# A change to a kernel

A Trainium2 kernel in Tile. Each change is traced through the code before it is run; then its result is given, and at the end why.

## The inputs

From the reference program:

~~~python
D_MODEL = 1024
BATCH = 1
SEQ = 256
DEPTH = 2
HEAD_DIM = 64
N_Q_HEADS = 8
N_KV_HEADS = 2
Q_PER_KV = N_Q_HEADS // N_KV_HEADS
ATTN_WIDTH = N_Q_HEADS * HEAD_DIM
KV_WIDTH = N_KV_HEADS * HEAD_DIM
N_BRANCH = 3
SSM_WIDTH = D_MODEL - ATTN_WIDTH
SSM_GROUP = 16
N_SSM_GROUPS = SSM_WIDTH // SSM_GROUP
SSM_STATE = 64
MIX_WIDTH = ATTN_WIDTH + SSM_WIDTH
PROJ_WIDTH = ATTN_WIDTH + 6 * KV_WIDTH + N_BRANCH * N_Q_HEADS + SSM_WIDTH
CMP_LEN = 32
CMP_STRIDE = 16
SLC_LEN = 64
N_SEL = 16
WINDOW = 512
Q_BLOCK = 128
DT_MIN = 1e-3
DT_MAX = 1e-1
D_FF = 2816
N_EXPERTS = 8
TOP_K = 2
N_DENSE = (DEPTH + 1) // 2
N_MOE = DEPTH // 2
DEEPNORM_ALPHA = (2.0 * DEPTH) ** 0.25
DEEPNORM_BETA = (8.0 * DEPTH) ** -0.25
LN_EPS = 1e-5
RMS_EPS = 1e-6
kernel_name = 'hybrid_nsa_s5_moe_deepnorm_block'
~~~

The reference program's inputs, by name, type and shape:

~~~text
x: float32 [1, 256, 1024]
c: float32 [1, 1024]
w_in: float32 [2, 1024, 1816]
cmp_pos_k: float32 [2, 32, 64]
cmp_pos_v: float32 [2, 32, 64]
cmp_w1_k: float32 [2, 32, 64, 64]
cmp_w2_k: float32 [2, 64, 64]
cmp_w1_v: float32 [2, 32, 64, 64]
cmp_w2_v: float32 [2, 64, 64]
ssm_a_re: float32 [2, 32, 64]
ssm_a_im: float32 [2, 32, 64]
ssm_log_dt: float32 [2, 32]
ssm_b_re: float32 [2, 32, 64, 16]
ssm_b_im: float32 [2, 32, 64, 16]
ssm_c_re: float32 [2, 32, 16, 64]
ssm_c_im: float32 [2, 32, 16, 64]
ssm_d: float32 [2, 32, 16]
ssm_w_glu: float32 [2, 512, 512]
norm_attn: float32 [2, 512]
norm_ssm: float32 [2, 512]
w_out: float32 [2, 1024, 1024]
ada_w: float32 [2, 1024, 6144]
ada_b: float32 [2, 6144]
ln_g: float32 [2, 2, 1024]
ln_b: float32 [2, 2, 1024]
ffn_w_gate: float32 [1, 1024, 2816]
ffn_w_up: float32 [1, 1024, 2816]
ffn_w_down: float32 [1, 2816, 1024]
moe_router: float32 [1, 1024, 8]
moe_w_gate: float32 [1, 8, 1024, 2816]
moe_w_up: float32 [1, 8, 1024, 2816]
moe_w_down: float32 [1, 8, 2816, 1024]
~~~

## The kernel

This version passes the check below. Parts that the changes do not touch are left out, as marked.

~~~python
import math
from contextlib import ExitStack
import concourse.bass as bass
import concourse.tile as tile
from concourse import mybir
from concourse.masks import make_identity
F32 = mybir.dt.float32
F32R = mybir.dt.float32r
BF = mybir.dt.bfloat16
I32 = mybir.dt.int32
U32 = mybir.dt.uint32
AF = mybir.ActivationFunctionType
OP = mybir.AluOpType
AX = mybir.AxisListType
PSUM = bass.MemoryType.PSUM
D = 1024
KT = 8
SEQ = 256
NT = 2
DEPTH = 2
ALPHA = (2.0 * DEPTH) ** 0.25
D_FF = 2816
NB = D_FF // 256
NEXP = 8
LN_EPS = 1e-5
RMS_EPS = 1e-6
NEG = -1.0e30
# ... lines 28 to 33 stand in the diff
    ([(7, 256), (0, 192), (1, 128)], [(6, 64), (5, 64), (4, 64), (3, 64), (2, 64)], (0, 80, 40)),
    ([(7, 256), (0, 256), (1, 256), (2, 192), (3, 128), (4, 128), (5, 128), (6, 128)], [], (0,) * 8),
]
NHL = 5
TURN = 6
START = 1
ASIDE = 30
SOON = 3
# ... lines 42 to 47 stand in the diff
        self.free_at = dict.fromkeys(names, -10)
    def take(self, names=None):
        for n in names or self.names:
            if self.free_at[n] is not None and self.now() >= self.free_at[n]:
                self.free_at[n] = None
                return n
    def free(self, n):
        self.free_at[n] = self.now() + self.rest
class Turns:
    def __init__(self, names):
        self.names = iter(names)
    def take(self):
        return next(self.names)
    def free(self, n):
        pass
class Room:
    def __init__(self, n=10 ** 9):
        self.n = n
    def take(self, n=1):
        if self.n < n:
            return False
        self.n -= n
        return True
    def free(self, n=1):
        self.n += n
class Trunk:
    def __init__(self, tc, ctx, io):
        self.tc, self.nc, self.ctx, self.io = tc, tc.nc, ctx, io
        self.cp = ctx.enter_context(tc.tile_pool(name="const", bufs=1))
        self.rawp = ctx.enter_context(tc.tile_pool(name="raw", bufs=4))
        self.act = ctx.enter_context(tc.tile_pool(name="act", bufs=1))
        self.ps = ctx.enter_context(tc.tile_pool(name="ps", bufs=1, space=PSUM))
        self.unit = 0
        self.aside = 0
    def bank(self, tag="B"):
        return self.ps.tile([128, 512], F32, tag=tag, name="bank" + tag, bufs={"A": 2, "B": 3, "C": 2, "D": 1}[tag])
# ... lines 84 to 87 left out
        for view, src in pieces:
# ... lines 89 to 95 left out
    def split(self, src, dst_view=None, m=512, into=None, engine=None):
        nc = self.nc
        H, L = into or (self.mx.tile([128, self.wide], F32R, tag=n, name=n, bufs=self.nhl)[:, :m] for n in "HL")
        if dst_view is None and len(src.shape) == 3:
            src = src.rearrange("p a n -> p (a n)")
# ... lines 101 to 106 left out
        self.parts = i, (engine or nc.vector).tensor_sub(Lv, src, Hv.bitcast(F32))
# ... lines 108 to 112 left out
        self.last = mm(out, ll, rh, start=False, stop=stop)
# ... lines 114 to 118 left out
    def consts(self):
        nc, cp = self.nc, self.cp
        self.ident = cp.tile([128, 128], F32, name="ident")
# ... lines 122 to 139 left out
        for tt in range(NT):
# ... lines 141 to 144 left out
        nc.vector.tensor_reduce(self.bm, self.ident.rearrange("p (h n) -> p h n", h=8),
                                axis=AX.X, op=OP.add)
    def params(self):
        nc, cp, io = self.nc, self.cp, self.io
# ... lines 149 to 173 left out
        pt = self.bank("C")
# ... lines 175 to 178 left out
        nc.scalar.activation(th, cc, AF.Tanh, scale=0.5)
# ... lines 180 to 183 left out
        pt = self.bank("C")
# ... lines 185 to 210 left out
        pt = self.bank("C")
# ... lines 212 to 220 left out
        pt = self.bank("D")
# ... lines 222 to 236 left out
    def ada_v(self, l, units):
        nc = self.nc
        for u in units:
            t = self.raw().rearrange("p (k n) -> p k n", k=KT)
            nc.sync.dma_start(t, self.io["ada_w"][l][:, 256 * u:256 * u + 256].rearrange("(k p) n -> p k n", p=128))
            acc = self.mx.tile([128, 256], F32, tag="asb", name="acc", bufs=1)
# ... lines 243 to 257 left out
        for hf in range(2):
# ... lines 259 to 268 left out
        for hf in range(2):
# ... lines 270 to 283 left out
    def ab_cols(self, l, i):
# ... lines 285 to 290 left out
        A = self.act.tile([128, 8], F32, tag="colA", name="colA", bufs=2)
        B = self.act.tile([128, 8], F32, tag="colB", name="colB", bufs=2)
# ... lines 293 to 296 left out
    def modulate(self, z, A, B, keep=None, behind=False):
        nc = self.nc
        if keep is None:
            HL = self.act.tile([128, 2, KT, SEQ], F32R, tag="hHL", name="hHL")
            H, L = HL[:, 0], HL[:, 1]
        halves = [self.parts] if behind else []
        for k2 in range(KT // 2):
# ... lines 304 to 310 left out
            for a in range(2):
                k = 2 * k2 + a
                src = pt[:, 256 * a:256 * a + 256]
# ... lines 314 to 334 left out
    def residual_norm(self, x, banks, grow):
        nc = self.nc
        st = [self.act.tile([128, 2, 6], F32, tag="st", name="st", bufs=2) for _ in range(NT)]
        for tt, hf in ((0, 0), (1, 0), (0, 1), (1, 1)):
            xs = x[:, tt, 512 * hf:512 * hf + 512]
# ... lines 340 to 353 left out
    def normalize(self, x, st, aside=0):
        nc = self.nc
        for tt in range(NT):
            xs = x[:, tt, :]
# ... lines 358 to 364 left out
        self.aside = aside
    def gain_bias(self, x, g, b):
        nc = self.nc
        for tt in range(NT):
# ... lines 369 to 373 left out
    def open_mix(self, mx):
        nc = self.nc
        self.mx = mx
        self.nt2 = 5
        self.wide, self.nhl = 512, 4
        t1, t2, t3 = self.early_tiles(F32, F32)
# ... lines 380 to 394 left out
    def t2(self, shape, dt=F32):
        return self.mx.tile(shape, dt, tag="t2", name="t2", bufs=self.nt2)
    def e2(self, shape, dt=F32):
        return self.mx.tile(shape, dt, tag="e2", name="e2", bufs=2)
# ... lines 399 to 413 left out
        nc, cp = self.nc, self.cp
        v = nc.vector
        tmp = [self.mx.tile([128, 224], F32, tag="t2", name="t2", bufs=5) for _ in range(5)]
# ... lines 417 to 494 left out
        return self.mx.tile(shape, F32, tag="sl", name="sl", bufs=3)
# ... lines 496 to 507 left out
        ident4 = self.ident.rearrange("p (s e h) -> p s e h", s=4, e=2)
        pt = self.bank(tag)
# ... lines 510 to 524 left out
        Xs = [self.mx.tile([128, 4, 2, 128], F32, tag="S%d" % i, name="X", bufs=1) for i in range(2)]
        for X in Xs:
# ... lines 527 to 584 left out
        for hf, e in enumerate((self.nc.gpsimd, self.nc.vector)):
# ... lines 586 to 607 left out
    def proj_T(self, raw, hH, hL, heads=False, pre=()):
        out = self.bank()
        for k2 in range(4):
            if not heads:
                H, L = pre[k2] if k2 < len(pre) else self.split(raw[:, 2 * k2:2 * k2 + 2, :])
# ... lines 613 to 616 left out
            for a in range(2):
                k = 2 * k2 + a
                H, L = hl[a]
# ... lines 620 to 624 left out
    def ssm_scan(self, l, uT):
        nc, mx = self.nc, self.mx
        v, g = nc.vector, nc.gpsimd
        mm = nc.tensor.matmul
        U = mx.tile([128, 16, 64], F32, tag="U", name="U", bufs=1)
# ... lines 630 to 682 left out
        xs = []
# ... lines 684 to 727 left out
        nc.scalar.activation(b, b, AF.Tanh, scale=GELU_C)
        nc.vector.scalar_tensor_tensor(out, b, 1.0, x, op0=OP.add, op1=OP.mult)
    def ssm_glu(self, l, raw, g2, gH, gL, oH, oL):
# ... lines 731 to 734 left out
        for i, k in enumerate((0, 2, 1, 3)):
            H, L = self.split(w[:, k, :])
# ... lines 737 to 754 left out
        self.nc.scalar.activation(H, src, AF.Identity, scale=col)
        self.nc.vector.scalar_tensor_tensor(L, src, col, H.bitcast(F32), op0=OP.mult, op1=OP.subtract)
# ... lines 757 to 766 left out
        nc.gpsimd.tensor_tensor(a, a, self.mhalf.to_broadcast([128, ss.shape[1]]), op=OP.pow)
        return a
    def compress(self, l, kvb, w1r, w2, hd):
        nc, mx = self.nc, self.mx
# ... lines 771 to 776 left out
        for x in range(2):
# ... lines 778 to 783 left out
            pos = self.pcol[l][:, 16 * x:16 * x + 16]
# ... lines 785 to 815 left out
        nc, mx = self.nc, self.mx
        v = nc.vector
        pt = self.bank("A")
# ... lines 819 to 822 left out
        pt = self.bank("A")
        for tt in range(NT):
# ... lines 825 to 829 left out
        v.tensor_reduce(mr, s, axis=AX.X, op=OP.max)
# ... lines 831 to 834 left out
        v.tensor_reduce(den, s, axis=AX.X, op=OP.add)
# ... lines 836 to 838 left out
        for tt in range(NT):
# ... lines 840 to 842 left out
        pt = self.bank("A")
        for tt in range(NT):
# ... lines 845 to 849 left out
        nc, mx = self.nc, self.mx
# ... lines 851 to 853 left out
        for tt in range(NT):
# ... lines 855 to 901 left out
    def mixer(self, l, x, after=None):
        nc, mx, io = self.nc, self.mx, self.io
        v = nc.vector
        w_in = io["w_in"][l].rearrange("(k p) n -> p k n", p=128)
        A, B = self.ab_cols(l, 0)
# ... lines 907 to 911 left out
        done = [0]
# ... lines 913 to 957 left out
        for k2 in range(4):
            H, L = self.split(t[:, 2 * k2:2 * k2 + 2, :])
# ... lines 960 to 965 left out
        for tt in range(NT):
# ... lines 967 to 969 left out
        H, L = self.split(t, lambda z: z.rearrange("p (k n) -> p k n", k=KT), KT * 24)
# ... lines 971 to 977 left out
        for tt in range(NT):
# ... lines 979 to 1002 left out
        for hf in range(2):
# ... lines 1004 to 1014 left out
        for hf in range(2):
# ... lines 1016 to 1020 left out
        for hf in range(2):
# ... lines 1022 to 1029 left out
    def out_proj(self, t, oH, oL, tag, last=False):
# ... lines 1031 to 1034 left out
        hl = {}
        for k, tt in order:
# ... lines 1037 to 1041 left out
    def ffn(self, l, x, fillers, after):
        nc, io = self.nc, self.io
        A, B = self.ab_cols(l, 1)
# ... lines 1045 to 1048 left out
        def up(b):
# ... lines 1050 to 1057 left out
            aa = self.mx.tile([128, 2, 2, SEQ], F32R, tag="uT" if b % 2 else "U", name="aHL", bufs=1)
# ... lines 1059 to 1062 left out
        def down(bs):
            t, hl = {}, {}
# ... lines 1065 to 1088 left out
    def open_moe(self, mo):
        self.mx = mo
        self.nt2 = 3
        self.wide, self.nhl = 1024, NHL
        self.unit = 0
        raw = [self.raw() for _ in range(4)]
        H, L, r = self.early_tiles(F32R, F32)
        self.hl = [H[:, 1024 * i:1024 * i + 1024] for i in range(5)], [L[:, 1024 * i:1024 * i + 1024] for i in range(4)]
        e = [r[:, 0:2048], r[:, 2048:4096]]
        self.ring = [e[0], raw[0], e[1], *raw[1:], mo.tile([128, 2048], F32, name="ring")]
        c = self.act.tile([128, 4, KT, 128], F32R, tag="hHL", name="xg")
        d = mo.tile([128, 2, KT, 128], F32R, name="xg2")
        self.chunks = [c[:, i] for i in range(4)] + [d[:, i] for i in range(2)]
        self.abuf = [mo.tile([128, 384], F32, name="ab%d" % i) for i in range(NB)]
    def moe_consts(self):
        nc, cp = self.nc, self.cp
        self.iota = cp.tile([128, 256], F32, name="iota")
        nc.gpsimd.iota(self.iota, pattern=[[1, 256]], base=0, channel_multiplier=0,
                       allow_small_or_imprecise_dtypes=True)
        self.onesb = cp.tile([128, 128], BF, name="onesb")
        nc.vector.memset(self.onesb, 1.0)
# ... lines 1110 to 1115 stand in the diff
        for i, plan in enumerate(PLANS[:-1]):
            for place, cap in plan[0] + plan[1]:
                nc.vector.memset(self.caps[:, i, place:place + 1], 8.0 * cap + 7.5)
    def route(self, x, l):
        nc, mx = self.nc, self.mx
# ... lines 1121 to 1123 left out
        self.mA, self.mB = self.ab_cols(l, 1)
        h = [t[:, 0:SEQ] for t in self.abuf[:KT]]
        self.modulate(x, self.mA, self.mB, keep=h)
        pt = self.bank("A")
# ... lines 1128 to 1139 left out
        for tt in range(NT):
# ... lines 1141 to 1149 left out
        pt = self.bank()
        for tt in range(NT):
            nc.tensor.matmul(pt[:, 16:24], self.onesb, M[:, tt, :], start=(tt == 0), stop=(tt == 1))
        for tt in range(NT):
# ... lines 1154 to 1157 left out
        pos = self.pos_e = small([128, NT, 8], "pos")
# ... lines 1159 to 1162 left out
        key = small([128, 8], "key")
        v.scalar_tensor_tensor(key, pt[:, 16:24], 8.0, iota8, op0=OP.mult, op1=OP.subtract)
        v.tensor_scalar(key, key, 7.0, None, op0=OP.add)
# ... lines 1166 to 1175 left out
        v.tensor_tensor(ok, sk.unsqueeze(1).to_broadcast([128, npl, 8]), self.caps, op=OP.is_le)
        fit = small([128, npl], "fit")
        v.tensor_reduce(fit, ok, axis=AX.X, op=OP.min)
# ... lines 1179 to 1191 left out
        gate = small([128, NT, 8], "gate")
# ... lines 1193 to 1200 left out
        self.pos = small([128, NT, 8], "posS")
        self.gate = small([128, NT, 8], "gateS")
        for src, dst in ((pos, self.pos), (gate, self.gate)):
# ... lines 1204 to 1227 left out
    def gather(self, wanted, xH, xL, out, pos=None, banks=None, t2=None, backs=None):
        nc, mx = self.nc, self.mx
        v = nc.vector
        banks, t2, backs = banks or Banks(), t2 or Room(), backs or Room()
        sel = mx.tile([128, NT, 256], F32R, tag="sel", name="sel", bufs=1)
        n = 0
        tiles = []
        for place, o, w, ch in wanted:
# ... lines 1236 to 1244 left out
        for k2 in range(KT // 2):
# ... lines 1246 to 1261 left out
            for a in range(2):
                k = 2 * k2 + a
                src = pt[:, 256 * a:256 * a + n]
                A, B = self.mA[:, k:k + 1], self.mB[:, k:k + 1]
# ... lines 1266 to 1283 left out
        for s, w, ch in tiles:
# ... lines 1285 to 1288 left out
            pt = self.bank(bn)
            for tt in range(NT):
                for r in range(128 // w):
                    nc.tensor.matmul(pt[w * r:w * r + w, 128 * tt:128 * tt + 128],
                                     sel[:, tt, s:s + w].bitcast(F32), self.ident, start=True, stop=True)
            yield
            t = mx.tile([128, SEQ], F32R, tag="selT", name="selT", bufs=8)
# ... lines 1296 to 1301 stand in the diff
        mm(o, xs[0], wL, start=False, stop=last and w == 64)
        if w == 128:
            mm(o, xs[1], wH, start=False, stop=last)
    def glu(self, tiles, gu, ab, banks, t2):
        nc = self.nc
        v = nc.vector
        gs = {}
        for n, ((w, _, _), g, o) in enumerate(zip(tiles, gu, ab)):
            if w == 128:
                nc.scalar.activation(o[:, 0:256], g[:, 0:256], AF.Silu)
            else:
                while not t2.take():
                    yield
                gs[n] = self.t2([128, 512])
                nc.scalar.activation(gs[n], g, AF.Copy)
        yield "read"
        for (w, _, _), g, o in zip(tiles, gu, ab):
            if w == 128:
                v.tensor_mul(o[:, 0:256], o[:, 0:256], g[:, 256:512])
        for n, z in gs.items():
            w, o = tiles[n][0], ab[n]
            while not (bn := banks.take()):
                yield
            pt = self.bank(bn)
            for i in range(4):
                nc.tensor.transpose(pt[:, 128 * i:128 * i + 128], z[:, 128 * i:128 * i + 128], self.ident)
            yield
            p4 = pt.rearrange("p (i r n) -> p i r n", i=4, r=2)
            z4 = z[:, 0:256].rearrange("p (i n) -> p i n", i=4)
            v.tensor_copy(z4, p4[:, :, 0])
            v.tensor_add(z4, z4, p4[:, :, 1])
            banks.free(bn)
            yield
            nc.scalar.activation(o[:, 0:128], z[:, 0:128], AF.Silu)
            yield
            v.tensor_mul(o[:, 0:128], o[:, 0:128], z[:, 128:256])
            t2.free()
        yield
        for (w, _, _), o in zip(tiles, ab):
            if w == 128:
                while not (bn := banks.take()):
                    yield
                pt = self.bank(bn)[:, 0:256]
                for i in range(2):
                    nc.tensor.transpose(pt[:, 128 * i:128 * i + 128], o[:, 128 * i:128 * i + 128], self.ident)
                yield
                nc.scalar.activation(o[:, 0:256], pt, AF.Copy)
                banks.free(bn)
        yield
    def turn(self, tiles, ab, out, rooms, engine):
        nc = self.nc
        for (w, _, _), o in zip(tiles, ab):
# ... lines 1354 to 1360 stand in the diff
            engine.tensor_sub(av[:, 1], src, av[:, 0].bitcast(F32))
            out.append(aa)
    def empty(self, Y, gr, out):
        for n, y in enumerate(Y):
            for hf in range(2):
                t = self.mx.tile([128, 512], F32, tag="yy", name="yy", bufs=4)
                self.nc.scalar.activation(t, y[hf], AF.Copy)
# ... lines 1368 to 1370 left out
    def scatter(self, place, tiles, ys, acc, banks):
        nc = self.nc
        v = nc.vector
        last = len(tiles) - 1
        for qr in range(4):
# ... lines 1376 to 1378 left out
            for n, (_, _, sT) in enumerate(tiles):
# ... lines 1380 to 1390 left out
                for tt in range(NT):
                    for i in range(2):
                        nc.tensor.matmul(pt[:, 256 * tt:256 * tt + 256], sT[:, 128 * tt:128 * tt + 128], HL[:, i],
                                         start=(n + tt + i == 0), stop=(n == last and tt == NT - 1 and i == 1))
            yield
            for tt in range(NT):
                gc = self.gate[:, tt, place:place + 1]
# ... lines 1398 to 1416 stand in the diff
                    nc.tensor.matmul(z[tt, hf], sT[:, 128 * tt:128 * tt + 128].bitcast(F32), ys[hf, n],
                                     start=(n == 0), stop=(n == len(tiles) - 1))
        mom = []
        for tt in range(NT):
            for hf in range(2):
                a = acc[:, tt, half[hf]]
                v.scalar_tensor_tensor(a, z[tt, hf], self.gate[:, tt, place:place + 1], a, op0=OP.mult, op1=OP.add)
            for hf in range(2):
                v.bn_stats(st[tt][:, hf, :], acc[:, tt, half[hf]])
            mom.append(self.moments(st[tt]))
        mean, rs = mom[1]
        nm = act.tile([128, 1], F32, tag="nm", name="nm")
        p.tensor_tensor(nm, mean, rs, op=OP.mult)
        p.tensor_scalar(nm, nm, -1.0, None, op0=OP.mult)
        xs = acc[:, 1, half[1]]
        nc.scalar.activation(xs, xs, AF.Identity, bias=nm, scale=rs)
        p.tensor_mul(xs, xs, g[:, half[1]])
        p.tensor_add(xs, xs, bb[:, half[1]])
        for tt, hf in ((0, 0), (0, 1), (1, 0)):
            xs = acc[:, tt, half[hf]]
            mean, rs = mom[tt]
            v.scalar_tensor_tensor(xs, xs, mean, g[:, half[hf]], op0=OP.subtract, op1=OP.mult)
            v.scalar_tensor_tensor(xs, xs, rs, bb[:, half[hf]], op0=OP.mult, op1=OP.add)
            nc.sync.dma_start(out[0, 128 * tt:128 * tt + 128, half[hf]], xs)
        nc.sync.dma_start(out[0, 128:256, half[1]], acc[:, 1, half[1]])
    def experts(self, plan, who, xH, xL, got, acc, pre, gr, aside, end):
# ... lines 1443 to 1452 stand in the diff
                self.units, self.aa, self.reads = {}, [], []
# ... lines 1454 to 1460 stand in the diff
            if cap > 192:
                uu, dd = ([Op(k, q, b, tags) for b in range(NB)] for k, tags in (("u", "BB"), ("d", "CA")))
                for b in range(NB + 1):
                    big += of(*uu[b:b + 1], *dd[max(b - 1, 0):b])
            else:
                for k, tags in (("u", "BC"), ("d", "CB")):
                    for b in range(NB):
                        big += of(Op(k, q, b, tags))
# ... lines 1469 to 1479 stand in the diff
        for p, share in enumerate(shares):
            part = big[n * p:n * p + n]
            if p == 0:
                slots += part[:first]
                part = part[first:]
# ... lines 1485 to 1491 stand in the diff
        large = dict(bigs)
        for n, (o, u) in enumerate(slots):
            if u == 0:
                o.first = n
            o.last = n
        need = {}
        for n, (o, u) in enumerate(slots):
            need.setdefault(o.q, n)
            if o.q in large or o.kind != "u" or u:
                continue
            kinds = {z.kind for z, _ in slots[max(o.first - NEAR, 0):o.last + NEAR] if z.q in large}
            o.spare = kinds != {"u"}
            o.tags = "B" if o.spare else "C"
# ... lines 1505 to 1513 stand in the diff
                first = 2 if until_slot[bigs[0][0]] >= t - SPAN else 0
                if sum(w for _, _, w in new) <= 256 and chunks(new) <= min(4, len(self.chunks) - first - chunks(old)):
                    batches[-1] = new
                    continue
            if ps:
                batches.append(ps)
        tiles = {bigs[0][0]: list(got)}
# ... lines 1521 to 1542 stand in the diff
                                  else self.moe_up_unit(w[o.q], o.b, i))
# ... lines 1544 to 1549 stand in the diff
            if n < len(pre):
# ... lines 1551 to 1563 stand in the diff
            H, L = hl.pop(n)
            ts = tiles[o.q]
            if o.kind == "u":
                if u == 0:
                    o.gu = [self.bank(tag) for _, tag in zip(ts, o.tags)]
                    o.held = True
                H, L = (z.rearrange("p (g k n) -> p k g n", g=2, k=2) for z in (H, L))
                for a in range(2):
                    k = 2 * u + a
                    for (wd, ch, _), g in zip(ts, o.gu):
                        self.products(g.rearrange("p (g n) -> p g n", g=2), wd, [self.chunks[c][:, k, :] for c in ch],
                                      H[:, a], L[:, a], k == 0, k == KT - 1)
            else:
                if u == 0 and o.b == 0:
                    Y[o.q] = [[self.bank(tag) for _ in range(2)] for _, tag in zip(ts, o.tags)]
                for hf in range(2):
                    c = slice(512 * hf, 512 * hf + 512)
# ... lines 1581 to 1589 stand in the diff
                else:
# ... lines 1591 to 1603 stand in the diff
            yield from work
            o.done = True
        def turn(o):
            while not glus[o.q, o.b].done:
                yield
            yield from self.turn(tiles[o.q], parts(o.q, o.b), o.aa, turns,
                                 nc.gpsimd if smalls and o.q in [e for e, _ in smalls[:-1]] else v)
            o.done = True
        def empty(q):
# ... lines 1613 to 1615 left out
            yield from self.empty(Y[q], gr, ys.setdefault(q, {}))
            full.remove(q)
        def scatter(q):
            while q in full or q not in ys:
                yield
# ... lines 1621 to 1627 stand in the diff
            for (p, _, _, _), t in zip(batch, out):
                tiles.setdefault(p, []).append(t)
            state["gather"] = None
        def start():
# ... lines 1632 to 1638 stand in the diff
            if back and not advance(back[0]):
                back.pop(0)
            if n >= 4 * START:
# ... lines 1642 to 1647 stand in the diff
                tick()
                n += 1
                assert n < 1000
# ... lines 1651 to 1656 stand in the diff
                    turns[wd].free()
            if o.kind == "u":
                procs.append(glu(o))
                if o.b == NB - 1:
                    for _, ch, _ in tiles[o.q]:
                        free.extend(ch)
            elif o.b == NB - 1:
                state["done"] += 1
                if state["done"] == len(caps):
                    state["last"] = o.q
                    return
                procs.append(empty(o.q))
                back.append(scatter(o.q))
# ... lines 1670 to 1684 stand in the diff
                complete(o.q)
            if o.kind == "d" and u == 0:
                until(lambda: o.done)
            if u == 0 and o.b == 0 or o.kind == "u" and u == 0:
                until(lambda: not full)
            if u == 0 and o.b == 0 and o.kind == "d":
                until(lambda: not any(z.held for z in ops if z.last < i))
            if o.kind == "u" and u == 0:
                tags = [t for _, t in zip(tiles[o.q], o.tags)]
                until(lambda: all(sum(z.reads.count(t) for z in ops) + tags.count(t) <= 2 for t in tags))
                o.reads = tags
            if o.spare and u == 0:
# ... lines 1697 to 1707 stand in the diff
        g, bb = self.ln_rows(l, 0, self.ring[2])
        for t in (g, bb):
            nc.scalar.activation(t, t, AF.Copy, scale=ALPHA)
        self.ready = {}
        self.prefetch(0, 1, 3, 4, 5, 6)
        pre = []
        for n in range(4):
            H, L = self.hl[0][n], self.hl[1][n]
# ... lines 1716 to 1719 left out
        xH = mx.tile([128, NT, D], F32R, tag="xH", name="xH", bufs=1)
        xL = mx.tile([128, NT, D], F32R, tag="xL", name="xL", bufs=1)
# ... lines 1722 to 1724 left out
        for tt, e in enumerate((v, p)):
# ... lines 1726 to 1731 left out
        for _ in first:
            pass
        acc = x
        for tt in range(NT):
# ... lines 1736 to 1738 left out
        gr = self.act.tile([128, D], F32, tag="grow", name="grow")
        plan = nc.values_load(self.plan[0:1, 0:1], min_val=0, max_val=len(PLANS) - 1)
        who = [nc.values_load(self.order[0:1, r:r + 1], engines=[mybir.EngineType.SP], min_val=0, max_val=7)
               for r in range(7)] + [0]
        unit = self.unit
        for a in tc.Switch(plan, len(PLANS)):
# ... lines 1745 to 1751 stand in the diff
        self.ep = self.ctx.enter_context(tc.tile_pool(name="early", bufs=1))
        with tc.tile_pool(name="mix", bufs=1) as mx:
            self.open_mix(mx)
            self.consts()
# ... lines 1756 to 1789 left out
            gr = grow[0]
# ... lines 1791 to 1793 left out
        with tc.tile_pool(name="moe", bufs=1) as mo:
# ... lines 1795 to 1805 left out
def kernel(**inputs):
# ... lines 1807 to 1813 left out
    for name in _INS:
        a = _np.ascontiguousarray(inputs[name])
        arrays[f"in_{name}_dram"] = a
        args.append(nc.dram_tensor(f"in_{name}_dram", a.shape, _mybir.dt.from_np(a.dtype), kind="ExternalInput").ap())
    for i, (shape, dtype) in enumerate(_OUTS):
        dt = _mybir.dt.from_np(_np.dtype(dtype))
        args.append(nc.dram_tensor(f"out_{i}_dram", shape, dt, kind="ExternalOutput").ap())
# ... lines 1821 to 1824 left out
~~~

## The check

Each version is built for the chip and then run in the instruction-level simulator with its race detector on. The run must end, and the outputs must be finite and agree with the reference within bounds. A version can fail by a data race, a semaphore race, a deadlock, NaN or inf, wrong values, a read of memory that it has not written, or a refusal by the build. The simulator fills memory that was never written with NaN and refuses most reads of bytes that still belong to an earlier tile. Tile gives a tile its slot at its first write; tiles of one tag take their slots in the order in which the code first writes them, while other ready work may be reordered; a deadlock over slots is found when the kernel is built.

## Change 1, to the kernel above

~~~diff
--- before.py
+++ after.py
@@ -28,6 +28,7 @@
 GELU_C = math.sqrt(2.0 / math.pi)
 MAGIC = 12582912.0
 PLANS = [
+    ([(7, 128), (0, 192), (1, 192)], [(6, 32), (5, 32), (4, 32), (3, 32), (2, 32)], (12, 72, 72)),
     ([(7, 128), (0, 192), (1, 192)], [(6, 64), (5, 64), (4, 64), (3, 64), (2, 64)], (20, 57, 73)),
     ([(7, 128), (0, 192), (1, 192), (2, 128)], [(6, 64), (5, 64), (4, 64), (3, 64)], (15, 51, 51, 15)),
     ([(7, 128), (0, 128), (1, 128), (2, 128), (3, 128), (4, 128), (5, 128), (6, 128)], [], (0,) * 8),
@@ -42,6 +43,9 @@
 NEAR = 2
 SPAN = 12
 REST = 3
+WHOLE = 32
+LATE = 2
+AHEAD = 3
 class Banks:
     def __init__(self, names="B", now=lambda: 0, rest=0):
         self.names, self.now, self.rest = names, now, rest
@@ -1110,6 +1114,8 @@
         self.tri = cp.tile([128, 128], BF, name="tri")
         nc.gpsimd.affine_select(out=self.tri, in_=self.onesb, compare_op=OP.is_gt, fill=0.0,
                                 base=0, pattern=[[1, 128]], channel_multiplier=-1)
+        self.ident4 = cp.tile([128, WHOLE], F32, name="ident4")
+        nc.vector.tensor_reduce(self.ident4, self.ident.rearrange("p (g n) -> p n g", n=WHOLE), axis=AX.X, op=OP.add)
         self.rw = cp.tile([128, KT, 8], F32, name="rw")
         nc.gpsimd.dma_start(self.rw, self.io["moe_router"][0].rearrange("(k p) e -> p k e", p=128))
         self.caps = cp.tile([128, len(PLANS) - 1, 8], F32, name="caps")
@@ -1296,6 +1302,100 @@
             nc.scalar.activation(t, pt[:, :256], AF.Copy)
             banks.free(bn)
             out.append((w, ch, t))
+    def gather_whole(self, places, chunk, xH, xL, banks):
+        nc, mx = self.nc, self.mx
+        v = nc.vector
+        sel = mx.tile([128, NT, 256], F32R, tag="sel", name="sel", bufs=1)
+        n = WHOLE * len(places)
+        for i in range(256 // WHOLE):
+            place = places[min(i, len(places) - 1)]
+            for tt in range(NT):
+                v.tensor_scalar(sel[:, tt, WHOLE * i:WHOLE * i + WHOLE], self.iota[:, 0:WHOLE],
+                                self.pos[:, tt, place:place + 1], None, op0=OP.is_equal)
+            if i % 2:
+                yield
+        for k2 in range(KT // 2):
+            while not (bn := banks.take()):
+                yield
+            pt = self.bank(bn)
+            for a in range(2):
+                k = 2 * k2 + a
+                i = 0
+                for tt in range(NT):
+                    for z in (xH, xL):
+                        nc.tensor.matmul(pt[:, 256 * a:256 * a + 256], z[:, tt, 128 * k:128 * k + 128], sel[:, tt, :],
+                                         start=(a == 0 and i == 0), stop=(a == 1 and i == 3))
+                        i += 1
+            yield
+            for a in range(2):
+                k = 2 * k2 + a
+                nc.scalar.activation(chunk[:, k, 0:n], pt[:, 256 * a:256 * a + n], AF.Identity,
+                                     bias=self.mB[:, k:k + 1], scale=self.mA[:, k:k + 1])
+            banks.free(bn)
+            yield
+    def glu_whole(self, g, o, banks, t2):
+        nc = self.nc
+        while not t2.take():
+            yield
+        z = self.t2([128, 512])
+        nc.scalar.activation(z, g, AF.Copy)
+        yield "read"
+        while not (bn := banks.take()):
+            yield
+        pt = self.bank(bn)[:, 0:4 * WHOLE]
+        for i in range(4):
+            nc.tensor.matmul(pt[:, WHOLE * i:WHOLE * i + WHOLE], z[:, 128 * i:128 * i + 128], self.ident4,
+                             start=True, stop=True)
+        t2.free()
+        yield
+        nc.scalar.activation(o, pt[:, 0:2 * WHOLE], AF.Silu)
+        yield
+        nc.vector.tensor_mul(o, o, pt[:, 2 * WHOLE:4 * WHOLE])
+        banks.free(bn)
+    def gain_whole(self, gr):
+        g4 = self.mx.tile([128, 512], F32, tag="grow4", name="grow4", bufs=1)
+        for i in range(128 // WHOLE):
+            r = slice(WHOLE * i, WHOLE * i + WHOLE)
+            self.nc.gpsimd.tensor_copy(g4[r], gr[r, 512 * (i % 2):512 * (i % 2) + 512])
+        return g4
+    def back_whole(self, place, out, banks, backs):
+        nc, mx = self.nc, self.mx
+        while not backs.take(2):
+            yield
+        sel = mx.tile([128, NT, 256], F32, tag="sel", name="selB", bufs=1)
+        nc.vector.memset(sel, 0.0)
+        for tt in range(NT):
+            for hf in range(2):
+                s = sel[:, tt, 128 * hf:128 * hf + 128].rearrange("p (i h n) -> p i h n", h=2, n=WHOLE)[:, :, hf, :]
+                nc.vector.tensor_scalar(s, self.iota[:, 0:WHOLE].unsqueeze(1).to_broadcast([128, 2, WHOLE]),
+                                        self.pos[:, tt, place:place + 1], None, op0=OP.is_equal)
+        yield
+        while not (bn := banks.take()):
+            yield
+        pt = self.bank(bn)
+        for hf in range(2):
+            for tt in range(NT):
+                c = 256 * hf + 128 * tt
+                nc.tensor.transpose(pt[:, c:c + 128], sel[:, tt, 128 * hf:128 * hf + 128], self.ident)
+        yield
+        for hf in range(2):
+            t = mx.tile([128, SEQ], F32, tag="selT", name="selW", bufs=8)
+            nc.scalar.activation(t, pt[:, 256 * hf:256 * hf + 256], AF.Copy)
+            out.append(t)
+        banks.free(bn)
+    def scatter_whole(self, place, sT, y, acc, banks):
+        nc = self.nc
+        for hf in range(2):
+            for tt in range(NT):
+                while not (bn := banks.take()):
+                    yield
+                pt = self.bank(bn)
+                nc.tensor.matmul(pt, sT[hf][:, 128 * tt:128 * tt + 128], y, start=True, stop=True)
+                yield
+                a = acc[:, tt, 512 * hf:512 * hf + 512]
+                nc.vector.scalar_tensor_tensor(a, pt, self.gate[:, tt, place:place + 1], a, op0=OP.mult, op1=OP.add)
+                banks.free(bn)
+                yield
     def products(self, o, w, xs, wH, wL, first, last):
         mm = self.nc.tensor.matmul
         mm(o, xs[0], wH, start=first, stop=False)
@@ -1354,7 +1454,7 @@
             while not rooms[w].take():
                 yield
             src = o[:, 0:2 * w].rearrange("p (i n) -> p i n", i=2)
-            aa = self.mx.tile([128, 2, 2 * w], F32R, tag="e%d" % w, name="eHL", bufs=3 if w == 128 else 4)
+            aa = self.mx.tile([128, 2, 2 * w], F32R, tag="e%d" % w, name="eHL", bufs=3)
             av = aa.rearrange("p i (r n) -> p r i n", r=2)
             nc.scalar.activation(av[:, 0], src, AF.Copy)
             yield
@@ -1398,19 +1498,26 @@
                 z, a = pt[:, 256 * tt:256 * tt + 256], acc[:, tt, c]
                 v.scalar_tensor_tensor(a, z, gc, a, op0=OP.mult, op1=OP.add)
             banks.free(bn)
-    def end(self, place, tiles, Y, acc, l, gr, out):
+    def end(self, place, tiles, Y, acc, l, gr, out, whole=None):
         nc, act = self.nc, self.act
         v, p = nc.vector, nc.gpsimd
         g, bb = self.ln_rows(l, 1, self.moe_raw())
         st = [act.tile([128, 2, 6], F32, tag="st", name="st", bufs=2) for _ in range(NT)]
         half = [slice(512 * hf, 512 * hf + 512) for hf in range(2)]
         ys = {}
-        for n, y in enumerate(Y):
+        z = {}
+        if whole:
+            y = self.mx.tile([128, 512], F32, tag="yy", name="yy", bufs=4)
+            v.tensor_mul(y, Y, whole[1])
+            for tt in range(NT):
+                for hf in range(2):
+                    z[tt, hf] = self.bank("B" if tt == 0 else "C")
+                    nc.tensor.matmul(z[tt, hf], whole[0][hf][:, 128 * tt:128 * tt + 128], y, start=True, stop=True)
+        for n, y in enumerate([] if whole else Y):
             for hf in range(2):
                 ys[hf, n] = self.mx.tile([128, 512], F32, tag="yy", name="yy", bufs=4)
                 v.tensor_mul(ys[hf, n], y[hf], gr[:, half[hf]])
-        z = {}
-        for tt in range(NT):
+        for tt in range(0 if whole else NT):
             for hf in range(2):
                 z[tt, hf] = self.bank("B" if tt == 0 else "C")
                 for n, (_, _, sT) in enumerate(tiles):
@@ -1443,10 +1550,11 @@
         nc, v = self.nc, self.nc.vector
         bigs, smalls, shares = plan
         caps = dict(bigs + smalls)
+        whole = [q for q, cap in smalls if cap == WHOLE]
         def cut(place):
             return [(place, o, min(128, caps[place] - o)) for o in range(0, caps[place], 128)]
         def chunks(ps):
-            return sum((w + 63) // 64 for _, _, w in ps)
+            return 1 if ps[:1] and ps[0] in whole else sum((w + 63) // 64 for _, _, w in ps)
         class Op:
             def __init__(self, kind, q, b, tags):
                 self.kind, self.q, self.b, self.tags = kind, q, b, tags
@@ -1454,7 +1562,7 @@
                 self.done = self.held = self.spare = False
                 ops.append(self)
         def of(*oo):
-            return [(o, u) for o in oo for u in range(4 if o.kind == "u" else 2)]
+            return [(o, u) for o in oo for u in range((4 if o.kind == "u" else 2) // (2 if o.q in whole else 1))]
         ops = []
         big, few = [], []
         for q, cap in bigs:
@@ -1469,11 +1577,12 @@
         prev = []
         for q, _ in smalls:
             for b in range(NB):
-                few += of(Op("u", q, b, ""), *prev)
-                prev = [Op("d", q, b, "A")]
+                few += of(Op("u", q, b, ""), *prev[:1 if len(prev) >= (LATE if whole else 1) else 0])
+                prev = prev[1 if len(prev) >= (LATE if whole else 1) else 0:] + [Op("d", q, b, "A")]
         few += of(*prev)
-        z = few[-16:]
-        few[-16:] = z[2:6] + z[8:12] + z[:2] + z[6:8] + z[12:]
+        if not whole:
+            z = few[-16:]
+            few[-16:] = z[2:6] + z[8:12] + z[:2] + z[6:8] + z[12:]
         slots = []
         n = len(big) // len(bigs) if bigs else 0
         first = 2 * len(self.ready)
@@ -1485,7 +1594,7 @@
             m = len(part) // 2
             for i in range(m):
                 slots += part[2 * i:2 * i + 2]
-                k = 2 * ((i + 1) * share // m - i * share // m)
+                k = (1 if whole else 2) * ((i + 1) * share // m - i * share // m)
                 slots += few[:k]
                 few = few[k:]
         slots += few
@@ -1505,9 +1614,14 @@
         free = [i for i in range(len(self.chunks)) if i not in got[0][1]]
         until_slot = {o.q: o.last for o, _ in slots if o.kind == "u"}
         batches = []
+        few = [q for q in sorted(need, key=need.get) if q in whole]
+        four = [few[i:i + 4] for i in range(0, len(few), 4)]
         for q in sorted(need, key=need.get):
+            if q in whole:
+                batches += [f for f in four if f[0] == q]
+                continue
             ps = cut(q)[1:] if q == bigs[0][0] else cut(q)
-            if batches:
+            if batches and not whole:
                 new = batches[-1] + ps
                 t = need[batches[-1][0][0]]
                 old = [p for b in batches[:-1] for p in b if until_slot[p[0]] >= t - SPAN]
@@ -1521,22 +1635,24 @@
         w = {q: self.weights(who[q]) for q in caps}
         state = dict(done=0, gather=None, now=0)
         t2, backs, yys = Room(self.nt2), Room(8 - len(got)), Room(4)
-        turns = {128: Room(3), 64: Room(4)}
+        turns = {128: Room(3), 64: Room(3)}
         banks = Banks("DB", lambda: state["now"], REST)
         glus = {(o.q, o.b): o for o in ops if o.kind == "u"}
         downs = {}
         for o in ops:
-            if o.kind == "d":
+            if o.kind == "d" and o.q not in whole:
                 downs.setdefault(o.first, []).append(o)
         Y, ys, full = {}, {}, set()
         acts = {}
         hl = {}
+        place = {n: i for i, n in enumerate([n for n, (o, _) in enumerate(slots) if o.q not in whole])}
+        selW, gain, held = {}, [], {}
         procs = []
         back = []
         def advance(p):
             return next(p, 0) != 0
         def load(o, u):
-            i = u // 2
+            i = u if o.q in whole else u // 2
             if i not in o.units:
                 if o.kind == "u":
                     o.units[i] = (self.ready[o.b, i] if (o.b, i) in self.ready and o.q == bigs[0][0]
@@ -1544,6 +1660,8 @@
                 else:
                     o.units[i] = self.moe_down_unit(w[o.q][2], o.b)
             t = o.units[i]
+            if o.q in whole:
+                return t
             return t[:, :, 2 * (u % 2):2 * (u % 2) + 2, :] if o.kind == "u" else t[:, u, :]
         def halves(n, which):
             o, u = slots[n]
@@ -1551,13 +1669,16 @@
                 hl[n] = pre[n]
                 return
             src = load(o, u)
-            z = self.hl[which][n % len(self.hl[which])]
+            if o.q in whole:
+                hl[n] = src
+                return
+            z = self.hl[which][place[n] % len(self.hl[which])]
             zv = z.rearrange("p (g k n) -> p g k n", g=2, k=2) if o.kind == "u" else z
             if which == 0:
                 nc.scalar.activation(zv, src, AF.Copy)
                 hl[n] = [z, zv, src]
             else:
-                (nc.gpsimd if n >= len(slots) - 54 and n % 3 == 2 else v).tensor_sub(zv, src, hl[n][1].bitcast(F32))
+                (nc.gpsimd if not whole and n >= len(slots) - 54 and n % 3 == 2 else v).tensor_sub(zv, src, hl[n][1].bitcast(F32))
                 hl[n] = hl[n][0], z
         def work(n):
             o, u = slots[n]
@@ -1581,9 +1702,31 @@
                     for (wd, _, _), a, y in zip(ts, o.aa, Y[o.q]):
                         self.products(y[hf], wd, [a[:, u, 0:128], a[:, u, 128:256]] if wd == 128 else [a[:, u, :]],
                                       H[:, c], L[:, c], o.b == 0 and u == 0, o.b == NB - 1 and u == 1)
+        def work_whole(n):
+            o, u = slots[n]
+            t = hl.pop(n)
+            if o.kind == "u":
+                if u == 0:
+                    o.gu = self.bank(o.tags)
+                    o.held = True
+                xs, c = tiles[o.q]
+                for a in range(4):
+                    nc.tensor.matmul(o.gu[WHOLE * a:WHOLE * a + WHOLE].rearrange("p (g n) -> p g n", g=2),
+                                     xs[:, 4 * u + a, c:c + WHOLE], t[:, :, a, :], start=(u == 0), stop=(u == 1))
+            else:
+                if o.b == 0:
+                    Y[o.q] = self.bank("A")
+                a = acts[o.q, o.b].rearrange("p (i n) -> p i n", i=2)
+                for i in range(2):
+                    for hf in range(2):
+                        r = WHOLE * (2 * i + hf)
+                        nc.tensor.matmul(Y[o.q][r:r + WHOLE], a[:, i, :], t[:, i, 512 * hf:512 * hf + 512],
+                                         start=(o.b == 0), stop=(o.b == NB - 1))
         def parts(q, b):
             if (q, b) not in acts:
-                if q in [e for e, _ in smalls]:
+                if q in whole:
+                    acts[q, b] = self.mx.tile([128, 2 * WHOLE], F32, tag="sab", name="sab", bufs=3)
+                elif q in [e for e, _ in smalls]:
                     acts[q, b] = [self.mx.tile([128, 128], F32, tag="sab", name="sab", bufs=3)]
                 elif caps[q] > 192:
                     acts[q, b] = [self.abuf[(2 * b + n) % NB] for n in range(2)]
@@ -1591,13 +1734,21 @@
                     acts[q, b] = [self.abuf[b][:, 256 * n:] for n in range(len(tiles[q]))]
             return acts[q, b]
         def glu(o):
-            work = self.glu(tiles[o.q], o.gu, parts(o.q, o.b), banks, t2)
+            if o.q in whole:
+                work = self.glu_whole(o.gu, parts(o.q, o.b), banks, t2)
+            else:
+                work = self.glu(tiles[o.q], o.gu, parts(o.q, o.b), banks, t2)
             while next(work) != "read":
                 yield
             o.held = False
             if o.spare:
                 banks.free("B")
             yield
+            if o.q in whole:
+                o.reads = []
+                yield from work
+                o.done = True
+                return
             next(work)
             o.reads = []
             yield
@@ -1621,7 +1772,29 @@
             yield from self.scatter(q, tiles[q], ys[q], acc, banks)
             yys.free(2 * len(tiles[q]))
             backs.free(len([z for z in tiles[q] if z not in got]))
+        def empty_whole(q):
+            y = self.mx.tile([128, 512], F32, tag="yy", name="yy", bufs=4)
+            while not yys.take(1):
+                yield
+            v.tensor_mul(y, Y[q], gain[0])
+            ys[q] = y
+        def scatter_whole(q):
+            while q not in ys or len(selW.get(q, [])) < 2:
+                yield
+            yield from self.scatter_whole(q, selW[q], ys[q], acc, banks)
+            yys.free(1)
+            backs.free(2)
         def gathers():
+            if batches[0][0] in whole:
+                qs = batches.pop(0)
+                c = free.pop(0)
+                chunk = self.chunks[c].bitcast(F32)
+                yield from self.gather_whole(qs, chunk, xH, xL, banks)
+                for i, q in enumerate(qs):
+                    tiles[q] = chunk, WHOLE * i
+                    held[q] = qs, c
+                state["gather"] = None
+                return
             batch = [(p, o, wd, [free.pop(0) for _ in range((wd + 63) // 64)]) for p, o, wd in batches.pop(0)]
             out = []
             yield from self.gather(batch, xH, xL, out, None, banks, t2, backs)
@@ -1632,7 +1805,7 @@
             if state["gather"] is None and batches and chunks(batches[0]) <= len(free):
                 state["gather"] = gathers()
         def complete(q):
-            until(lambda: len(tiles.get(q, [])) == len(cut(q)))
+            until(lambda: q in tiles if q in whole else len(tiles.get(q, [])) == len(cut(q)))
         def tick(n=10 ** 9):
             state["now"] += 1
             procs[:] = [p for p in procs if advance(p)]
@@ -1642,6 +1815,10 @@
                 start()
                 if state["gather"] is not None:
                     advance(state["gather"])
+        def asides():
+            yield from aside(banks)
+            if whole:
+                gain.append(self.gain_whole(gr))
         def until(there):
             n = 0
             while not there():
@@ -1651,6 +1828,24 @@
         def after(n):
             o, u = slots[n]
             if n != o.last:
+                return
+            if o.q in whole:
+                if o.kind == "u":
+                    procs.append(glu(o))
+                    if o.b == NB - LATE:
+                        back.append(self.back_whole(o.q, selW.setdefault(o.q, []), banks, backs))
+                    if o.b == NB - 1:
+                        qs, c = held[o.q]
+                        qs.remove(o.q)
+                        if not qs:
+                            free.append(c)
+                elif o.b == NB - 1:
+                    state["done"] += 1
+                    if state["done"] == len(caps):
+                        state["last"] = o.q
+                        return
+                    procs.append(empty_whole(o.q))
+                    back.append(scatter_whole(o.q))
                 return
             if o.kind == "d":
                 for wd, _, _ in tiles[o.q]:
@@ -1670,15 +1865,29 @@
         for i in range(-NHL + 1, len(slots)):
             for o in [o for f in range(TURN + 1) for o in downs.get(f, [])] if i == 0 else downs.get(i + TURN, []) if i > 0 else []:
                 procs.append(turn(o))
-            soon = slots[max(i, 0):max(i, 0) + SOON]
+            soon = slots[max(i, 0):max(i, 0) + SOON + (AHEAD if whole else 0)]
             banks.names = "D" if any(o.spare and u == 0 for o, u in soon) else "DB"
             tick(i)
             if i + NHL - 1 < len(slots):
                 halves(i + NHL - 1, 0)
             n = i + NHL - 2
-            if 0 <= n < len(slots) and len(hl[n]) == 3:
+            if 0 <= n < len(slots) and isinstance(hl[n], list) and len(hl[n]) == 3:
                 halves(n, 1)
-            if i < 0:
+            for j in [j for j in [i + AHEAD] if 0 <= j < len(slots) and slots[j][0].q in whole]:
+                o, u = slots[j]
+                if o.kind == "u" and u == 0:
+                    if o.b == 0:
+                        complete(o.q)
+                    until(lambda: not full)
+                    until(lambda: sum(z.reads.count(o.tags) for z in ops) < 2)
+                    o.reads = [o.tags]
+                    if o.spare:
+                        until(lambda: banks.take("B"))
+                if o.kind == "d":
+                    until(lambda: glus[o.q, o.b].done)
+                work_whole(j)
+                after(j)
+            if i < 0 or slots[i][0].q in whole:
                 continue
             o, u = slots[i]
             if o.kind == "u" and u == 0 and o.b == 0:
@@ -1697,11 +1906,12 @@
                 until(lambda: banks.take("B"))
             work(i)
             after(i)
-            if i == ASIDE:
-                back.append(aside(banks))
+            n_split = place[i]
+            if n_split == ASIDE:
+                back.append(asides())
         until(lambda: not procs and not back)
         q = state["last"]
-        end(q, tiles[q], Y[q])
+        end(q, tiles[q], Y[q], (selW[q], gain[0]) if q in whole else None)
     def moe(self, l, x, out):
         nc, mx, tc = self.nc, self.mx, self.tc
         v, p = nc.vector, nc.gpsimd
@@ -1745,7 +1955,7 @@
             self.unit = unit
             with tc.manual_schedule():
                 self.experts(PLANS[a], who, xH, xL, got, acc, pre, gr, lambda banks: self.gate_row_steps(l, 1, gr, banks),
-                             lambda q, tiles, Y: self.end(q, tiles, Y, acc, l, gr, out))
+                             lambda q, tiles, Y, w: self.end(q, tiles, Y, acc, l, gr, out, w))
     def run(self, out):
         nc, tc, io = self.nc, self.tc, self.io
         v = nc.vector
~~~

### Trace

1. The hunks in the diff's order.
 - `PLANS` gains a first plan: bigs 7/0/1 (128, 192, 192), five smalls of cap 32, shares (12, 72, 72). Constants `WHOLE=32`, `LATE=2`, `AHEAD=3`.
 - `ident4` [128,32]; `caps` grows with `len(PLANS)`.
 - New `gather_whole` (tag `sel`), `glu_whole` (t2, one bank), `gain_whole` (`grow4`), `back_whole` (tags `sel`, `selT`), `scatter_whole`.
 - `e%d` becomes 3 buffers and `turns[64]` becomes `Room(3)`.
 - `end` gains a whole path.
 - Slot list, batches, `halves`, `work_whole`, `parts`, `after` and the main loop gain whole paths.

2. Arithmetic of the whole path. `ident4[p,n]` is 1 where p mod 32 = n. `work_whole` writes `o.gu[32a:32a+32]`, a = 0..3, with k = 4u+a, `start` at u=0 and `stop` at u=1. Does one start erase another's sum? The Trainium skill on PSUM says the zero region is bank × quadrant, and each a has its own quadrant. The `glu_whole` product with `ident4` then sums the four quadrants, giving gate in columns 0:64 and up in 64:128. The `tensor_mul(o, o, pt[...])` has only one PSUM input. This closes.

3. Down path. Output rows r = 32(2i+hf) hold half hf. `gain_whole` puts `gr[r, 512*(i%2)...]` in quadrant i, so the half equals i%2 = hf. `back_whole` writes the selection into columns (i h n) at h = hf and zero elsewhere, so `sT[hf]` picks quadrants hf and 2+hf. GpSimd copies SBUF to SBUF on equal partitions. The values are consistent.

4. Is `gain[0]` set before `empty_whole`? `asides` is appended at split slot 30, in the first big's part; the first small's last down is few index 36, in the second part. The order holds unless `back` stalls for very long.

5. `turns[64]` = 3 matches the 3 buffers of `e64`; both changed together. `yy` is 4 against `Room(4)`. `backs` is 7: experts 0 and 1 take 2+2, one whole takes 2. These close.

6. Tag `sel` has `bufs=1`, and two generators now use it: a gather (`state["gather"]`) and `back_whole` (in `back`). Neither takes a room for it. Can they overlap?

 Slots: each big is 11·4 + 11·2 = 66 slots, so n = 66. Caps ≤ 192 issue all 44 up slots, then 22 down. Few: 11·3·5 = 165.

 With `LATE=2` the first small's u9 ends at few index 5+3·7 = 26. The second small's `u_b` ends at 32+3b, so its u9 ends at 59; the third's at 92.

 Part 1 (expert 0) begins at few index 12, with m = 33 pairs and share 72. Few slots through pair 22 number 22·72//33 = 48, through pair 21 they are 45. So after pair 22 come indices 57, 58, 59: a down, then both halves of u9 of expert 5.

 Pair 22 is big slots 42 and 43, the last up slots of expert 0. Call slot 43 S; u9 ends at S+3.

7. Chunks at that point. There are 6; `got` holds 2, leaving 4. Batches in need order: [6,5,4,3] takes 1, [0] takes 3, [1] needs 3, [2] needs 1. Expert 7's last up returns 2, too few for [1]. Expert 0's last up, slot S, returns 3, so gather [1] may start only after `after(S)`.

8. Iteration S: `work_whole(S+3)` and `after(S+3)` run first, with `o.b == NB - LATE` (9), appending `back_whole(5)`. Then `after(S)` frees expert 0's chunks. Both become ready on the same tick, S+1. `tick` advances `back[0]` first, then `start()` and the gather. If `back` holds nothing else, `back_whole` writes its `sel` (memset and four compares on VectorE) and yields; gather [1] then writes its own `sel`, which has the same single slot. Those VectorE writes wait for `back_whole`'s transposes, not yet issued.

9. Are those transposes issued before TensorE needs a later VectorE result? They need a bank. The glu of u9 is in `procs`, which advance first: it reads at S+1 and takes a bank at S+2. `banks.names` is "D" while a spare up is in the next six slots. u9's neighbours include slots S (an up) and S+4 (a down), so `kinds != {"u"}` and it is spare; u10, at S+7, has only downs near it and is spare too. So at S+2 through S+4 the name is "D" alone. The glu holds D from S+2 to S+4 and `REST` is 3, so D comes back around S+7, and the glu of slot S, also in `procs`, may claim it earlier than `back`.

10. Meanwhile `halves(S+4, 1)`, a VectorE `tensor_sub`, is emitted at iteration S+1 behind the blocked `sel` writes, and `work(S+4)` on TensorE reads that L. The transposes fall behind `work(S+4)`. The cycle is: VectorE `sel` write → release of `selB` by its transposes → TensorE behind `work(S+4)` → L from VectorE behind the `sel` write. The skill says ScalarE/VectorE queues are strict FIFO and matmuls keep program order. `with tc.manual_schedule()` wraps this code; it points to the written order being kept.

11. Could another order avoid it? If something ahead in `back` delays `back_whole(5)`, gather [1] owns `sel` and uses it through four `k2` rounds and the `selT` transposes, many ticks; the memset of `selB` then waits on those in the same fashion. Escape needs `back` to be held past the gather, or `until` ticks at S+4 to pass D to `back_whole`. Some lines of `gather` and `tick` are left out, so exact ticks are not certain, but no printed line orders the two users of `sel`.

12. Remaining places. `end` in whole form takes two B and two C banks, after procs drain. `place` numbers only split slots, and `isinstance(hl[n], list)` skips whole tiles. The `scatter_whole` wait on `selW` is served by the earlier `back_whole` in the serial `back`. Nothing fails there.

13. Weighing: the arithmetic holds. The dominant fault is the single `sel` slot shared by two interleaved generators, meeting at the end of expert 0's ups. A slot cycle found at build is the forecast; the residual doubt is the exact tick timing.

Verdict before the run: it deadlocks (chance of passing: 36 in 100).

### Result

The version deadlocked.

~~~text
DeadlockException: Deadlock detected!
Tile selB_9970 (needed by I-9971, InstMemset from kernel.py::1366) is waiting for a slot of tag 'sel' of pool 'moe' (bufs=1); all of that tag's slots are held by sel_9315.
If the tiles on a line above must be live at the same time, raise bufs= for their tag or give some of them another tag.
  line 2031, in kernel: with _tile.TileContext(nc) as tc:
~~~

## Trying a fix

Step 6 found the fault; step 11 gives the message's order. A gather's `sel_9315` holds the one slot of `sel`, and the memset of `selB_9970`, I-9971, waits. A repair can admit one user until its last read is emitted; a `Room(1)` adds no SBUF.

~~~diff
--- before.py
+++ after.py
@@ -1359,7 +1359,9 @@
             self.nc.gpsimd.tensor_copy(g4[r], gr[r, 512 * (i % 2):512 * (i % 2) + 512])
         return g4
-    def back_whole(self, place, out, banks, backs):
+    def back_whole(self, place, out, banks, backs, sels):
         nc, mx = self.nc, self.mx
         while not backs.take(2):
+            yield
+        while not sels.take():
             yield
         sel = mx.tile([128, NT, 256], F32, tag="sel", name="selB", bufs=1)
@@ -1378,4 +1380,5 @@
                 c = 256 * hf + 128 * tt
                 nc.tensor.transpose(pt[:, c:c + 128], sel[:, tt, 128 * hf:128 * hf + 128], self.ident)
+        sels.free()
         yield
         for hf in range(2):
@@ -1636,4 +1639,5 @@
         state = dict(done=0, gather=None, now=0)
         t2, backs, yys = Room(self.nt2), Room(8 - len(got)), Room(4)
+        sels = Room(1)
         turns = {128: Room(3), 64: Room(3)}
         banks = Banks("DB", lambda: state["now"], REST)
@@ -1786,4 +1790,6 @@
             backs.free(2)
         def gathers():
+            while not sels.take():
+                yield
             if batches[0][0] in whole:
                 qs = batches.pop(0)
@@ -1794,4 +1800,5 @@
                     tiles[q] = chunk, WHOLE * i
                     held[q] = qs, c
+                sels.free()
                 state["gather"] = None
                 return
@@ -1799,4 +1806,5 @@
             out = []
             yield from self.gather(batch, xH, xL, out, None, banks, t2, backs)
+            sels.free()
             for (p, _, _, _), t in zip(batch, out):
                 tiles.setdefault(p, []).append(t)
@@ -1834,5 +1842,5 @@
                     procs.append(glu(o))
                     if o.b == NB - LATE:
-                        back.append(self.back_whole(o.q, selW.setdefault(o.q, []), banks, backs))
+                        back.append(self.back_whole(o.q, selW.setdefault(o.q, []), banks, backs, sels))
                     if o.b == NB - 1:
                         qs, c = held[o.q]
~~~

Each user of `sel` now starts writing only after the previous user's last read has been emitted, so the slot's release never depends on later code. The new risk is a gather that holds `sel` while it wants `backs`: experts 0 and 1 take 2 + 2 and one whole expert 2, that is 6 of 7. Left-out lines and a second fault behind the first, in banks or space, remain the larger doubt. Chance of passing: 71 in 100.

The patched version was refused by the build.

~~~text
DOES NOT COMPILE: [INTERNAL_ERROR] [NCC_INLA001] Unhandled exception with message: === BIR verification failed ===
Reason: Instruction output is consumed by FP32r matmult I-7074 but is not rounded to FP32r
Instruction: I-7180
Opcode: Activation
Instruction Source: (Activation: I-7180)Source Kernel "kernel:"File "kernel.py",line 1332
Output index: 0
Argument AP:
Access Pattern: [[4096,128],[1,128]]
Offset: 2048
Memory Location: {xg_6722}@SB<0,62912>(128x16384)#Internal DebugInfo: <xg_6722||[128, 4, 8, 128]>
[cut]
~~~

### A second try, on top of the first

The slot fault is gone, and one it hid shows; the message is cut. Activation I-7180, line 1332, in `gather_whole`, writes `xg_6722` as F32 at offset 2048, chunk 2. FP32r matmult I-7074 needs rounded data. Only chunk 2's first user precedes it, so likely I-7074 reads another chunk of `xg` and the build judges the whole tile. `self.chunks[c].bitcast(F32)` set it off. Rounding the write would drop the low part, so an F32 tile of its own is needed. Chunk 5 becomes one per branch, F32 for whole plans, adding no space. Places 6, 5, 4, 3 fill it; place 2 reuses columns 0:32 once place 6's ups are issued. Chunks 2 to 4 still serve expert 0.

~~~diff
--- before.py
+++ after.py
@@ -1102,6 +1102,6 @@
         self.ring = [e[0], raw[0], e[1], *raw[1:], mo.tile([128, 2048], F32, name="ring")]
         c = self.act.tile([128, 4, KT, 128], F32R, tag="hHL", name="xg")
-        d = mo.tile([128, 2, KT, 128], F32R, name="xg2")
-        self.chunks = [c[:, i] for i in range(4)] + [d[:, i] for i in range(2)]
+        d = mo.tile([128, 1, KT, 128], F32R, name="xg2")
+        self.chunks = [c[:, i] for i in range(4)] + [d[:, 0]]
         self.abuf = [mo.tile([128, 384], F32, name="ab%d" % i) for i in range(NB)]
     def moe_consts(self):
@@ -1615,5 +1615,8 @@
             o.spare = kinds != {"u"}
             o.tags = "B" if o.spare else "C"
-        free = [i for i in range(len(self.chunks)) if i not in got[0][1]]
+        xw = self.mx.tile([128, 1, KT, 128], F32 if whole else F32R, tag="xg3", name="xg3", bufs=1)
+        self.chunks[5:] = [xw[:, 0]]
+        free = [i for i in range(5 if whole else 6) if i not in got[0][1]]
+        spot = [5]
         until_slot = {o.q: o.last for o, _ in slots if o.kind == "u"}
         batches = []
@@ -1794,6 +1797,6 @@
             if batches[0][0] in whole:
                 qs = batches.pop(0)
-                c = free.pop(0)
-                chunk = self.chunks[c].bitcast(F32)
+                c = spot.pop(0)
+                chunk = self.chunks[c]
                 yield from self.gather_whole(qs, chunk, xH, xL, banks)
                 for i, q in enumerate(qs):
@@ -1811,5 +1814,5 @@
             state["gather"] = None
         def start():
-            if state["gather"] is None and batches and chunks(batches[0]) <= len(free):
+            if state["gather"] is None and batches and chunks(batches[0]) <= len(spot if batches[0][0] in whole else free):
                 state["gather"] = gathers()
         def complete(q):
@@ -1846,6 +1849,6 @@
                         qs, c = held[o.q]
                         qs.remove(o.q)
-                        if not qs:
-                            free.append(c)
+                        if tiles[o.q][1] == 0:
+                            spot.append(c)
                 elif o.b == NB - 1:
                     state["done"] += 1
~~~

No F32 write now lands in a tile that an FP32r matmult reads. Gathers start as before: expert 0 finds three chunks, expert 1 five after expert 0's ups, and place 2 finds chunk 5 released by place 6. The split of `xg2` keeps 8 KiB per partition. The risks are left-out code that expects a sixth chunk earlier, and a numeric or race fault that the build has hidden so far. Chance of passing: 70 in 100.

The patched version passed the check.

The run confirms `Room(1)` on `sel` and chunk 5's own tile together. The first try ran `Room(1)` alone and no longer met the slot deadlock; chunk 5's tile was not tested alone, what I-7074 reads stays a guess, and the patched version was not run on a chip. "Only chunk 2's first user precedes it" is wrong: I-7180 likely is that use; "still" too: expert 0 had chunks 3 to 5. The patch cures both faults; the users of `sel` now take turns, as its one slot requires; `tiles[o.q][1] == 0` suits only a one-place second batch.

## Why change 1 failed

The deciding rule follows from the check's: a tile takes its slot at its first write, so under a fixed order the release of that slot must not depend on that write or on code placed after it on its engine. Before the change the printed writer of `sel` inside `experts` was `gather`, and `state["gather"]` admits one gather at a time. `back_whole` runs from `back`, outside that guard.

The second rule comes from the build's message: the output of an instruction such as this Activation, when an FP32r matmul consumes it, must be rounded to FP32r. `bitcast(F32)` changes the dtype of the write, not the tile that the message names. The run agrees with separate tiles as the cure; it does not show how finely the build tells the bytes of one tile apart.

On a chip. The build stops while the instructions are being ordered, so no program exists and nothing reaches a chip.

The trace in hindsight. Step 6 decided it, with its single `sel` slot, two generators and no room; the recount of slots in steps 6 to 8 (57 to 59 after big slots 42 and 43, u9 at S+3) agrees with the code.

Step 10 is false in direction: "VectorE `sel` write → release of `selB` by its transposes". The message shows the order that step 11 gave as the alternative. Step 8 reached its order only under "If `back` holds nothing else", which the result does not bear out for the pair named.

Step 11 rested on left-out lines of `gather`, and is false in counting `tick` among the code left out: the listing and the diff together print all of it, with `back[0]` advanced before `start()` and the gather. The result leaves open which gather held the slot.

Step 12's "Nothing fails there" holds for the places it names, but neither it nor step 13 meets the second fault: no step weighed the F32 writes of `gather_whole` into the F32R tile `xg`. The patched version passed only after those writes had a tile of their own.

To carry over. When a change gives a tag another user under `manual_schedule`, check whether more of its tiles can be live between yields than the tag has slots, and whether a room, or the order of the code itself, keeps each first write behind the last read of the tile whose slot it takes. When a change writes F32 through a `bitcast` of an F32R tile, check whether an FP32r matmul reads that tile.
